# Two-layer latent and context backbone with mixers and product-key experts

A Trainium2 kernel in Tile, and a series of changes to it. Each change is traced through the code, then its result is given.

The kernel keeps a 512-token residual `xT` in SBUF and runs, per layer, a `mixer` (gated branches, pooling, attention) and a `peer` expert stage. The expert stage weights a dense pass over all expert rows by retrieved gates and reads some tokens' rows with indirect DMAs on Pool. Weights arrive by DMA as fp32, `load_split` makes an F32R high part and a remainder, and three matmul products accumulate in PSUM. A `Background` object interleaves generator jobs, such as context work, gathers and modulation columns, with the foreground at each `Weights.take`. Recorded tile dependencies and the slot counts of each tag order the engines, and inside `peer` Pool also follows program order.

## The inputs

The reference program's inputs, by name, type and shape:

~~~text
x: float32 [1, 512, 1024]
c: float32 [1, 1024]
ctx: float32 [1, 256, 1024]
c_ctx: float32 [1024]
w_mod: float32 [2, 1024, 6144]
b_mod: float32 [2, 6144]
g_mix: float32 [2, 1024]
g_ffn: float32 [2, 1024]
w_in: float32 [2, 1024, 4608]
attn_sink: float32 [2, 8]
pool_w: float32 [2, 4, 64, 64]
pool_scale: float32 [2, 256]
sgu_w: float32 [2, 4, 128, 128]
sgu_b: float32 [2, 4, 128]
w_br_attn: float32 [2, 512, 1024]
w_br_pool: float32 [2, 256, 1024]
w_br_sgu: float32 [2, 256, 1024]
w_out: float32 [2, 1024, 1024]
peer_wq: float32 [2, 1024, 2048]
peer_subkeys: float32 [2, 8, 2, 128, 128]
peer_u: float32 [2, 16384, 1024]
peer_v: float32 [2, 16384, 1024]
g_final: float32 [1024]
~~~

## The kernel

This version passes the check below. Parts that the changes do not touch are left out, as marked.

~~~python
from contextlib import ExitStack
import numpy as np
import concourse.bass as bass
import concourse.tile as tile
from concourse import mybir
from concourse._compat import with_exitstack
F32 = mybir.dt.float32
F32R = mybir.dt.float32r
F16 = mybir.dt.float16
I32 = mybir.dt.int32
U32 = mybir.dt.uint32
AF = mybir.ActivationFunctionType
ALU = mybir.AluOpType
AX = mybir.AxisListType
PSUM = bass.MemoryType.PSUM
DRAM = bass.MemoryType.DRAM
P = 128
D = 1024
NCH = D // P
SEQ = 512
CTX = 256
DEPTH = 2
EPS = 1e-6
NEG = -1e30
FLOW = -3.0e38
NM = 48
NEXP = P * P
SHUF = [(i + 16) % 32 for i in range(32)]
SLOTS = 128
NCAND = 136
GT = 32
GI = 4
GATHERED = (0, 128)
BRANCHES = ((2, "wbrS", 2), (1, "wbrP", 2), (0, "wbrA", 4))
RESIDENT = (40, 48)
RAW = ((3, 3), (3, 3))
class Background:
# ... lines 38 to 41 left out
    def add(self, gen, rate):
        job = [gen, rate, 0.0]
        self.jobs.append(job)
        return job
    def step(self, job):
        self.busy = True
        if next(job[0], self) is self:
            self.jobs.remove(job)
        self.busy = False
    def tick(self):
        if self.busy:
            return
        for job in list(self.jobs):
            job[2] += job[1]
            while job[2] >= 1.0 and job in self.jobs:
                job[2] -= 1.0
                self.step(job)
    def drain(self, job):
        while job in self.jobs:
            self.step(job)
@with_exitstack
def tile_backbone(ctx: ExitStack, tc: tile.TileContext, A, out):
    nc = tc.nc
    pe, dve, act, pool, sp = nc.tensor, nc.vector, nc.scalar, nc.gpsimd, nc.sync
    cp = ctx.enter_context(tc.tile_pool(name="const", bufs=1))
    dr = ctx.enter_context(tc.tile_pool(name="scratch", bufs=1, space=DRAM))
    bg = Background()
    A["vf"] = A["v"].rearrange("l i j d -> (l i j) d")
    def const(name, shape, dt, src):
        t = cp.tile(shape, dt, name=name)
        sp.dma_start(t, src)
        return t
    ident = const("ident", [P, P], F32, A["k_ident"])
    identR = cp.tile([P, P], F32R, name="identR")
    dve.tensor_copy(identR, ident)
    mask = cp.tile([P, 384], F32R, name="mask")
    with tc.tile_pool(name="tmp", bufs=1) as tmp:
        mask32 = tmp.tile([P, 384], F32, name="mask32")
        sp.dma_start(mask32, A["k_mask"])
        dve.tensor_copy(mask, mask32)
    io2 = cp.tile([P, P, 2], F16, name="io2")
    pool.iota(io2, pattern=[[1, P], [0, 2]], base=0, channel_multiplier=0, allow_small_or_imprecise_dtypes=True)
    io8 = cp.tile([P, 16, 8], F16, name="io8")
    pool.iota(io8, pattern=[[1, 16], [0, 8]], base=0, channel_multiplier=0, allow_small_or_imprecise_dtypes=True)
    ones = cp.tile([P, 1], F32, name="ones")
    dve.memset(ones, 1.0)
    onesR = cp.tile([P, P], F32R, name="onesR")
    dve.tensor_copy(onesR, ones.to_broadcast([P, P]))
    xT = cp.tile([P, NCH, SEQ], F32, name="xT")
    kcz = cp.tile([P, 2, 2, CTX], F32R, name="kcz")
    dve.memset(kcz.rearrange("p a b t -> p (a b t)").bitcast(F32), 0.0)
    vc = cp.tile([P, 2, P], F32, name="vc")
    gains = const("gains", [P, 5, NCH], F32, A["gains"])
    mod = [cp.tile([P, 2, NM], F32, name=f"mod{l}") for l in range(DEPTH)]
    bm = const("bm", [P, DEPTH, NM], F32, A["bmod"])
    cD = dr.tile([P, NCH, CTX], F32, name="cD")
    ctx_right = ExitStack()
    def load_silu(pl):
        silu = pl.tile([P, 2, D], F32, name="silu", tag="silu", bufs=1)
# ... lines 101 to 104 left out
    def mod_cols(pl, tag, bufs, silu, l, o, conds):
        w = pl.tile([P, D], F32, name="wm", tag=tag, bufs=bufs)
        sp.dma_start(w, A["wmodT"][l, o])
        for cd in conds:
            j = w if cd == conds[-1] else pl.tile([P, D], F32, name="mj", tag="mj", bufs=1)
# ... lines 110 to 121 left out
    def mods_pe(pl, ps, l, conds):
        for g in range(4):
            o = 8 + 2 * g
            w = pl.tile([P, NCH, 256], F32, name="wmn", tag="wmn", bufs=2)
            sp.dma_start(w, A["wmodN"][g])
            p = ps.tile([P, 256], F32, name="pmod", tag="mm")
            for c in range(NCH):
                pe.matmul(p[:2], conds[:, c], w[:, c], start=c == 0, stop=c == NCH - 1)
            r = pl.tile([2, 256], F32, name="rmod", tag="rmod", bufs=2)
            act.copy(r, p[:2])
            t = ps.tile([P, 2, 2], F32, name="tmod", tag="po", bufs=1)
# ... lines 133 to 144 left out
    def raw_pool(es, bufs, parts=2):
        rawp[:] = [es.enter_context(tc.tile_pool(name="wr", bufs=1)), bufs, parts]
# ... lines 147 to 152 left out
    def load_split(src, n, own):
        raw = rawp[0].tile([P, n], F32, name="wraw", tag="wraw", bufs=rawp[1])
        sp.dma_start(raw, src)
        hp_, bufs = (own, 1) if own else (rawp[0], rawp[2])
        hi = hp_.tile([P, n], F32R, name="whi", tag="whi", bufs=bufs)
        lo = hp_.tile([P, n], F32R, name="wlo", tag="wlo", bufs=bufs)
        act.copy(hi, raw)
        sub_engine().tensor_tensor(lo, raw, hi.bitcast(F32), op=ALU.subtract)
        return hi, lo
    class Weights:
        def __init__(self, srcs, ahead=1, own=None):
            self.srcs = list(srcs)
            self.own = own
            self.ahead = ahead
            self.first = True
            self.ready = [load_split(*self.srcs.pop(0), own) for _ in range(ahead)]
        def take(self):
            if self.first:
                bg.tick()
            while self.srcs and len(self.ready) <= self.ahead:
                self.ready.append(load_split(*self.srcs.pop(0), self.own))
            got = self.ready.pop(0)
            if not self.first:
                bg.tick()
            return got
    def split(hi, lo, src):
        act.copy(hi, src)
        dve.tensor_tensor(lo, src, hi.bitcast(F32), op=ALU.subtract)
    def mm3(ps, wh, wl, xh, xl):
        n = len(wh)
        for i in range(n):
            pe.matmul(ps, wh[i], xh[i], start=i == 0, stop=False)
            pe.matmul(ps, wh[i], xl[i], start=False, stop=False)
        for i in range(n):
            pe.matmul(ps, wl[i], xh[i], start=False, stop=i == n - 1)
    def chunks(t, n=NCH, w=P):
        return [t[:, i * w:(i + 1) * w] for i in range(n)]
    def rsqrt(r, v, wk, n):
        y = wk.tile([P, n], F32, name="nr", tag="nr", bufs=2)
        t = wk.tile([P, n], F32, name="nt", tag="nt", bufs=2)
# ... lines 193 to 198 left out
    class Norm:
        def __init__(self, name, T, v, wk, tags, bufs):
            self.nb = T // P
            self.T, self.v, self.wk, self.tags, self.bufs = T, v[:, :self.nb], wk, tags, bufs
            self.r = cp.tile([P, self.nb], F32, name=f"rms{name}")
            self.n = 0
            self.sums = []
        def add(self, x):
            i = self.n % 4
            q = self.wk.tile([P, self.T], F32, name="nsq", tag=self.tags[i > 0], bufs=self.bufs[i > 0])
            act.activation(q, x, AF.Square)
            if i == 0:
                self.sums.append(q)
            elif self.n < NCH - 1:
                (dve if self.n > 3 else pool).tensor_tensor(self.sums[-1], self.sums[-1], q, op=ALU.add)
            else:
                self.sums.append(q)
            self.n += 1
            if self.n == NCH - 1:
                dve.tensor_tensor(self.sums[1], self.sums[1], self.sums[0], op=ALU.add)
            if self.n == NCH:
                for i in (1, 2):
                    for b in range(self.nb):
                        pe.matmul(self.v[:, b:b + 1], self.sums[i][:, b * P:(b + 1) * P], ones, start=i == 1 and b == 0,
                                  stop=i == 2 and b == self.nb - 1)
                dve.tensor_scalar(self.r, self.v, 1.0 / D, EPS, op0=ALU.mult, op1=ALU.add)
                rsqrt(self.r, self.r, self.wk, self.nb)
    def norm(name, x, T, wk, ps, tags, bufs):
        n = Norm(name, T, ps.tile([P, 512], F32, name="nv", tag="mm"), wk, tags, bufs)
        for c in x:
            n.add(c)
        return n.r
    def rstd_bc(r, T, wk, ps, nt):
        nb = T // P
        rh = wk.tile([P, nb], F32R, name="nrh", tag="nrh", bufs=1)
        rl = wk.tile([P, nb], F32, name="nrl", tag="nrl", bufs=1)
        dve.tensor_copy(rh, r)
        dve.tensor_tensor(rl, r, rh.bitcast(F32), op=ALU.subtract)
        dh, dl = (wk.tile([P, nb, P], F32R, name="ndg", tag="at", bufs=nt) for _ in range(2))
        for b in range(nb):
            dve.tensor_scalar(dh[:, b], ident, rh.bitcast(F32)[:, b:b + 1], None, op0=ALU.mult)
            act.mul(dl[:, b], ident, rl[:, b:b + 1])
        bc = ps.tile([P, T], F32, name="nbc", tag="mm")
        pe.matmul(bc, onesR, dh.rearrange("p b t -> p (b t)"), start=True, stop=False)
        pe.matmul(bc, onesR, dl.rearrange("p b t -> p (b t)"), start=False, stop=True)
        return bc
    def modulate(x, T, r, m, base, hp, wk, ps, nt, into=None):
        bc = rstd_bc(r, T, wk, ps, nt)
        h = None
        if into is None:
            h = hp.tile([P, 2, NCH, T], F32R, name="h", tag="h", bufs=1)
            into = parts(h)
        for c in range(NCH):
            t = wk.tile([P, T], F32, name="nx", tag="at", bufs=nt)
            dve.scalar_tensor_tensor(t, x[c], m[:, base + 8 + c:base + 9 + c], bc, op0=ALU.mult, op1=ALU.mult)
            sh = m[:, base + c:base + c + 1]
            if c % 4 == 1:
                act.activation(t, t, AF.Identity, bias=sh)
                act.copy(into[0][c], t)
                pool.tensor_tensor(into[1][c], t, into[0][c].bitcast(F32), op=ALU.subtract)
            else:
                act.activation(into[0][c], t, AF.Identity, bias=sh)
                dve.scalar_tensor_tensor(into[1][c], t, sh, into[0][c].bitcast(F32), op0=ALU.add, op1=ALU.subtract)
        return h
    def parts(h):
        return [h[:, 0, c] for c in range(NCH)], [h[:, 1, c] for c in range(NCH)]
    def proj(ps, ws, hh, hl, T):
        wh, wl = ws.take()
        p = ps.tile([P, T], F32, name="pj", tag="mm")
        mm3(p, chunks(wh), chunks(wl), hh, hl)
        return p
    def zero_padded(kz, src):
        for k in range(2):
            r = slice(64 * k, 64 * k + 64)
            split(kz[r, k, 0], kz[r, k, 1], src[r])
    def values(ps, l, hh, hl, nb, vN, gv):
        nv = P if gv is None else 384
        pt = []
        for _ in range(nb // 2):
            pc = ps.tile([P, 1024], F32, name="pvv", tag="pc", bufs=2)
            pt += [pc[:, :nv], pc[:, 512:512 + nv]]
        for c2 in range(NCH // 2):
            cc = slice(2 * c2, 2 * c2 + 2)
            raw = rawp[0].tile([P, 2, nv], F32, name="wvr", tag="wraw", bufs=rawp[1])
            sp.dma_start(raw, A["wvs"][l][:, cc, :nv])
            wh = rawp[0].tile([P, 2, nv], F32R, name="wvh", tag="whi", bufs=rawp[2])
            wl = rawp[0].tile([P, 2, nv], F32R, name="wvl", tag="wlo", bufs=rawp[2])
            split(wh, wl, raw)
            for k in range(2):
                c = 2 * c2 + k
                for b in range(nb):
                    s = slice(b * P, (b + 1) * P)
                    pe.matmul(pt[b], hh[c][:, s], wh[:, k], start=c == 0, stop=False)
                    pe.matmul(pt[b], hl[c][:, s], wh[:, k], start=False, stop=False)
                    pe.matmul(pt[b], hh[c][:, s], wl[:, k], start=False, stop=c == NCH - 1)
        for b in range(nb):
            act.copy(vN[:, b], pt[b][:, :P])
            if gv is not None:
                act.activation(gv[:, b], pt[b][:, P:], AF.Gelu_apprx_tanh)
    def ctx_keys_values(l, x, pk, ps):
        h = pk.tile([P, 2, NCH, CTX], F32R, name="hc")
        hh, hl = parts(h)
        r = norm("c1", x, CTX, pk, ps, ("nsum", "nsq"), (2, 2))
        yield
        modulate(x, CTX, r, mod[l][:, 1], 0, None, pk, ps, 3, into=(hh, hl))
        yield
        kc = pk.tile([P, CTX], F32, name="kc")
        act.copy(kc, proj(ps, Weights([(A["winT"][l, 0], D)]), hh, hl, CTX))
        zero_padded(kcz, kc)
        yield
        values(ps, l, hh, hl, 2, vc, None)
    def mixer(l, x, r, lat, ps, start=None, settle=None, clear=None, after_attention=None, finish=None):
        T = SEQ if lat else CTX
        nb = T // P
        m = mod[l][:, 0 if lat else 1]
        with ExitStack() as es:
            raw_pool(es, 3, 2 if lat else 3)
            pl = es.enter_context(tc.tile_pool(name="mx", bufs=1))
            NAT = 4
            h = modulate([x[:, c] for c in range(NCH)], T, r, m, 0, pl, pl, ps, NAT)
            hh, hl = parts(h)
            if start is not None:
                start(pl, ps)
            def wbr(br, wn, nk):
# ... lines 323 to 327 left out
            vN = pl.tile([P, nb, P], F32, name="vN") if lat else vc
            uv = pl.tile([P, 2, 2 * T], F32, name="uv", tag="yF")
# ... lines 330 to 334 left out
            vs = pl.tile([P, nb], F32, name="vs")
            for b in range(nb):
                j = pl.tile([P, 256], F32, name="vj", tag="rs", bufs=2)
# ... lines 338 to 343 left out
            sw = pl.tile([P, 4, P], F32, name="sw")
            sp.dma_start(sw, A["sguT"][l])
            sb = pl.tile([P, 2, P], F32, name="sb")
            for i in range(2):
                for k in range(2):
                    sp.dma_start(sb[64 * k:64 * k + 64, i], bass.AP(
                        tensor=A["sgub"].tensor, offset=A["sgub"].offset + (l * 4 + 2 * i + k) * P, ap=[[0, 64], [1, P]]))
            pw = pl.tile([P, 2, P], F32, name="pw")
            dve.memset(pw, 0.0)
            for i in range(2):
                for k in range(2):
                    sp.dma_start(pw[64 * k:64 * k + 64, i, 64 * k:64 * k + 64], A["poolw"][l, 2 * i + k])
            psc = pl.tile([P, 2], F32, name="psc")
            sp.dma_start(psc, A["pscale"][l])
            W = T + 16
            means = []
            for i in range(2):
                z = pl.tile([P, W], F32, name="z", tag="at", bufs=NAT)
                pool.memset(z[:, :8], 0.0)
                pool.memset(z[:, 8 + T:], 0.0)
                act.copy(z[:, 8:8 + T], proj(ps, ws, hh, hl, T))
                inv = pl.tile([P, T], F32, name="inv", tag="tt", bufs=3)
                sp.dma_start(inv, A["k_invl" if lat else "k_invc"][:, i])
                prev, s = z, 1
                for lev in range(2 * i + 2):
                    nxt = pl.tile([P, W], F32, name="zw", tag="at", bufs=NAT)
                    part = slice(0, P)
                    if lev == 2 * i + 1:
                        pool.tensor_copy(nxt[:64], prev[:64])
# ... lines 373 to 382 left out
                d = pl.tile([P, T], F32, name="pd", tag="rs", bufs=2)
# ... lines 384 to 386 left out
            ys = pl.tile([P, 2, 2, T], F32R, name="ys", tag="ys")
            for i in range(2):
                p = ps.tile([P, nb, P], F32, name="pm", tag="mm")
# ... lines 390 to 393 left out
                t = pl.tile([P, T], F32, name="yt", tag="tt", bufs=3)
# ... lines 395 to 397 left out
            mg = pl.tile([P, NCH, T], F32, name="mg", tag="mg", bufs=1)
            mr = []
            def branch(br, wn, nk):
                if br == 0:
                    yh = pl.tile([P, 4, T], F32R, name="yh", tag="yp")
                    yl = pl.tile([P, 4, T], F32R, name="yl", tag="ys")
# ... lines 404 to 409 left out
                for o in range(NCH):
                    pg = proj(ps, ws, hh, hl, T)
                    th = pl.tile([P, T], F32, name="th", tag="tt", bufs=3)
                    act.activation(th, pg, AF.Tanh, scale=0.5)
                    wh, wl = ws.take()
                    pb = ps.tile([P, T], F32, name="pb", tag="mm")
# ... lines 416 to 418 left out
                    else:
                        t = pl.tile([P, T], F32, name="mt", tag="tt", bufs=3)
                        dve.scalar_tensor_tensor(t, th, 1.0, pb, op0=ALU.add, op1=ALU.mult)
                        (pool if br == 1 or o < 6 else dve).tensor_tensor(mg[:, o], mg[:, o], t, op=ALU.add)
                        if br == 0:
                            split(mr[0][o], mr[1][o], mg[:, o])
                    yield
            def whole(steps):
                for _ in steps:
                    pass
            whole(branch(*BRANCHES[0]))
            if settle is not None:
                settle()
            yp = pl.tile([P, 2, 2, T], F32R, name="yp", tag="yp")
            for i in range(2):
                p = ps.tile([P, T], F32, name="pp", tag="mm")
                pe.matmul(p, pw[:, i], means[i], start=True, stop=True)
                t = pl.tile([P, T], F32, name="pt", tag="tt", bufs=3)
                act.mul(t, p, psc[:, i:i + 1])
                split(yp[:, 0, i], yp[:, 1, i], t)
            second = branch(*BRANCHES[1])
            if clear is not None:
                clear()
            ea = ExitStack()
            at = ea.enter_context(tc.tile_pool(name="att", bufs=1))
            if lat:
                cos = at.tile([P, T], F32, name="cos")
                sp.dma_start(cos, A["k_cos"])
                sin = at.tile([P, T], F32, name="sin")
                sp.dma_start(sin, A["k_sin"])
            def rope(t):
                s = pl.tile([P, T], F32, name="rs", tag="rs", bufs=2)
# ... lines 451 to 454 left out
            kT = at.tile([P, T], F32, name="kT", tag="qT", bufs=2)
            act.copy(kT, proj(ps, ws, hh, hl, T))
            if lat:
                rope(kT)
                kz = at.tile([P, 2, 2, T], F32R, name="kz")
# ... lines 460 to 463 left out
            sk = at.tile([P, 8], F32, name="sk")
            sp.dma_start(sk, bass.AP(tensor=A["sink"].tensor, offset=A["sink"].offset + l * 8, ap=[[0, P], [1, 8]]))
            nsk = at.tile([P, 8], F32, name="nsk")
            dve.tensor_scalar(nsk, sk, -1.0, None, op0=ALU.mult)
            yF = pl.tile([P, 4, T], F32, name="yF", tag="yF")
            def scores(qs2, g, b):
# ... lines 470 to 475 left out
                for kv in range(2):
                    hd = 4 * kv + g
                    s = pl.tile([P, nw + CTX], F32, name="s", tag="at", bufs=NAT)
                    st = at.tile([P, 4], F32, name="st", tag="st", bufs=6)
                    pc = ps.tile([P, 1024], F32, name="pc", tag="pc", bufs=2)
# ... lines 481 to 496 left out
                    dg = at.tile([P, P], F32, name="dg", tag="dg", bufs=4)
# ... lines 498 to 500 left out
            def weigh(po, pr, segs, qs):
                for n0 in range(0, len(segs), 2):
                    sg = segs[n0:n0 + 2]
                    pt = ps.tile([P, 2, 2, P], F32, name="ptp", tag="mm")
# ... lines 505 to 508 left out
                    sT = pl.tile([P, 2, 2, P], F32, name="sT", tag="rs", bufs=2)
# ... lines 510 to 521 left out
            for g in range(4):
                q = at.tile([P, T], F32, name="qT", tag="qT", bufs=2)
# ... lines 524 to 526 left out
                qs2 = at.tile([P, 2, T], F32R, name="qs2", tag="qs2", bufs=2)
                split(qs2[:, 0], qs2[:, 1], q)
                finish_block()
                po = ps.tile([P, T], F32, name="po", tag="po", bufs=1)
# ... lines 531 to 541 left out
            mp = es.enter_context(tc.tile_pool(name="mr", bufs=1))
            for n in range(2):
                mr.append([mp.tile([P, T], F32R, name=f"mr{n}{o}") for o in range(NCH - 1)]
                          + [pl.tile([P, T], F32R, name="mr", tag="at", bufs=NAT)])
            whole(branch(*BRANCHES[2]))
            mh, ml = mr
            nr = Norm(f"f{l}{int(lat)}", T, ps.tile([P, T], F32, name="nv", tag="po", bufs=1), pl, ("rs", "tt"), (2, 3))
            for o in range(NCH):
                wh, wl = ws.take()
                p = ps.tile([P, T], F32, name="pw_", tag="mm")
# ... lines 552 to 557 left out
    def retrieval(pk, ps, l, h, T, R, sc, nsc, own=None):
        nb = T // P
        hh, hl = parts(h)
        R += [dict(sf=pk.tile([P, 2, 16, 8], F16, name=f"sf{b}"), ts=pk.tile([P, 16, 8], F32, name=f"ts{b}"),
                  tp=pk.tile([P, 16, 8], U32, name=f"tp{b}"), si=pk.tile([P, 2, 16, 8], U32, name=f"si{b}")) for b in range(nb)]
        ws = Weights([(A["wq"][l, n], D) for n in range(16)], 0, own)
        for hd in range(8):
            sbk = pk.tile([P, 2, P], F32, name="sbk", tag="sbk", bufs=2)
            sp.dma_start(sbk, A["subk"][l][:, 2 * hd:2 * hd + 2])
            sv = [pk.tile([P, 2, 16], F32, name="sv", tag=f"sv{b}", bufs=2) for b in range(nb)]
            for p_ in range(2):
                wh, wl = ws.take()
                pq = ps.tile([P, T], F32, name="pq", tag="mm")
                mm3(pq, chunks(wh), chunks(wl), hh, hl)
                q = pk.tile([P, T], F32, name="q", tag="q", bufs=2)
                act.copy(q, pq)
                s = ps.tile([P, nb, P], F32, name="sc", tag=sc, bufs=nsc)
                for b in range(nb):
                    pe.matmul(s[:, b], q[:, b * P:(b + 1) * P], sbk[:, p_], start=True, stop=True)
                for b in range(nb):
                    s2 = pk.tile([P, P], F32, name="s2", tag="s2", bufs=2)
                    si = R[b]["si"][:, p_, :, hd]
                    v = sv[b][:, p_]
                    dve.max(v[:, 0:8], s[:, b])
                    dve.max_index(si[:, 0:8], v[:, 0:8], s[:, b])
                    dve.match_replace(s2, in_to_replace=v[:, 0:8], in_values=s[:, b], imm_value=FLOW)
                    dve.max(v[:, 8:16], s2)
                    dve.max_index(si[:, 8:16], v[:, 8:16], s2)
                if p_ == 0:
                    yield
            for b in range(nb):
                cand = pk.tile([P, NCAND], F32, name="cand", tag="cand", bufs=2)
                v1, v2 = sv[b][:, 0], sv[b][:, 1]
                dve.tensor_tensor(cand[:, :P].rearrange("p (a b) -> p a b", a=8),
                                  v1[:, 0:8].unsqueeze(2).to_broadcast([P, 8, 16]),
                                  v2[:, None, :].to_broadcast([P, 8, 16]), op=ALU.add)
                dve.tensor_scalar(cand[:, P:], v1[:, 8:16], v2[:, 0:1], None, op0=ALU.add)
                c2 = pk.tile([P, NCAND], F32, name="c2", tag="c2", bufs=2)
                ts, tp = R[b]["ts"][:, :, hd], R[b]["tp"][:, :, hd]
                dve.max(ts[:, 0:8], cand)
                dve.max_index(tp[:, 0:8], ts[:, 0:8], cand)
                dve.match_replace(c2, in_to_replace=ts[:, 0:8], in_values=cand, imm_value=FLOW)
                dve.max(ts[:, 8:16], c2)
                dve.max_index(tp[:, 8:16], ts[:, 8:16], c2)
            yield
    def experts(pk, r, nk=16):
        def sm(name, dt=F32, bufs=1):
            return pk.tile([P, SLOTS], dt, name=name, tag=name, bufs=bufs)
        tp = r["tp"].rearrange("p k h -> p (k h)").bitcast(I32)
        hi_i, lo_i = sm("hi_i", I32), sm("lo_i", I32)
        dve.tensor_scalar(hi_i, tp, 4, None, op0=ALU.arith_shift_right)
        dve.tensor_scalar(lo_i, tp, 15, None, op0=ALU.bitwise_and)
        hf, lf, ge = sm("hf"), sm("lf"), sm("ge")
        dve.tensor_copy(hf, hi_i)
        dve.tensor_copy(lf, lo_i)
        dve.scalar_tensor_tensor(ge, hf, 8.0, lf, op0=ALU.is_ge, op1=ALU.mult)
        a_, b_ = sm("a_", F16), sm("b_", F16)
        dve.tensor_tensor(a_, hf, ge, op=ALU.add)
        dve.tensor_tensor(b_, lf, ge, op=ALU.subtract)
        dve.tensor_copy(r["sf"], r["si"])
        res = []
        for n, (pos, nm) in enumerate(((a_, "ri"), (b_, "rj"))):
            t = sm(nm)
            for k0 in range(0, 16, nk):
                ks = slice(k0, k0 + nk)
                oh = pk.tile([P, nk, 16, 8], F16, name="loh", tag="loh", bufs=1)
                dve.tensor_tensor(oh, pos.rearrange("p (k h) -> p k h", k=16)[:, ks, None, :].to_broadcast([P, nk, 16, 8]),
                                  io8[:, None].to_broadcast([P, nk, 16, 8]), op=ALU.is_equal)
                dve.tensor_tensor(oh, oh, r["sf"][:, n][:, None].to_broadcast([P, nk, 16, 8]), op=ALU.mult)
                for w in (8, 4, 2):
                    dve.tensor_tensor(oh[:, :, :w], oh[:, :, :w], oh[:, :, w:2 * w], op=ALU.add)
                dve.tensor_tensor(t.rearrange("p (k h) -> p k h", k=16)[:, ks], oh[:, :, 0], oh[:, :, 1], op=ALU.add)
            res.append(t)
        e = sm("e")
        e3 = e.rearrange("p (k h) -> p k h", k=16)
        dve.tensor_tensor(e3, r["ts"], r["ts"][:, 0:1].to_broadcast([P, 16, 8]), op=ALU.subtract)
        act.activation(e, e, AF.Exp)
        z = pk.tile([P, 8], F32, name="zz", tag="zz", bufs=2)
        dve.reduce_sum(z, e.rearrange("p (k h) -> p h k", k=16), axis=AX.X)
        dve.reciprocal(z, z)
        dve.tensor_tensor(e3, e3, z[:, None, :].to_broadcast([P, 16, 8]), op=ALU.mult)
        return res[0], res[1], e
    gp = ctx.enter_context(tc.tile_pool(name="gat", bufs=1))
    g4 = [None]
    NG4 = 4
    def gather_prepare(pk, ps, l, r, h, t0, n, slot, nk=16):
        ri, rj, e = experts(pk, r, nk)
        b = dict(n=n, t0=t0, hN=gp.tile([P, D], F32, name="hN", tag=f"hN{slot}"),
                 idx=gp.tile([P, SLOTS], I32, name="idx", tag=f"idx{slot}"),
                 gate=gp.tile([P, SLOTS], F32, name="gate", tag=f"gate{slot}"), dots=gp.tile([P, SLOTS], F32, name="dots", tag="dots"))
        f = pk.tile([P, SLOTS], F32, name="f", tag="hf", bufs=1)
        dve.tensor_scalar(f, ri, float(P), float(l * NEXP), op0=ALU.mult, op1=ALU.add)
        dve.tensor_tensor(b["idx"], f, rj, op=ALU.add)
        dve.tensor_copy(b["gate"], e)
        for half in range(2):
            pt = ps.tile([P, 4, P], F32, name="ph", tag="mm")
            for k in range(4):
                c = 4 * half + k
                pe.matmul(pt[:, k], h[:, 0, c, t0:t0 + P], identR, start=True, stop=False)
                pe.matmul(pt[:, k], h[:, 1, c, t0:t0 + P], identR, start=False, stop=True)
            act.copy(b["hN"][:, half * 512:half * 512 + 512], pt.rearrange("p k d -> p (k d)"))
        return (ri, rj, e), b
    def gather(blocks, wait):
        def rows(table, b, s):
            g = g4[0].tile([P, D], F32, name="g4", tag="g4", bufs=NG4)[:b["n"]]
            pool.indirect_dma_start(out=g, out_offset=None, in_=A[table],
                                    in_offset=bass.IndirectOffsetOnAxis(ap=b["idx"][:b["n"], s:s + 1], axis=0))
            return g
        lag = NG4 - 2
        for _ in range(wait):
            yield
        for b in blocks:
            hN, dots, gate = (b[k][:b["n"]] for k in ("hN", "dots", "gate"))
            for table in ("u", "vf"):
                got = [rows(table, b, s) for s in range(lag)]
                for s in range(SLOTS):
                    if s + lag < SLOTS:
                        got.append(rows(table, b, s + lag))
                    g = got.pop(0)
                    w = gate[:, s:s + 1]
                    if table == "u":
                        ins = dve.tensor_tensor_reduce(out=g, in0=g, in1=hN, op0=ALU.mult, op1=ALU.add, scale=1.0, scalar=0.0,
                                                 accum_out=dots[:, s:s + 1])
                    elif s == 0:
                        ins = dve.tensor_scalar(hN, g, w, None, op0=ALU.mult)
                    else:
                        ins = dve.scalar_tensor_tensor(hN, g, w, hN, op0=ALU.mult, op1=ALU.add)
                    if bg.in_order:
                        tc.keep_in_program_order(ins)
                    yield
                if table == "u":
                    act.activation(dots, dots, AF.Gelu_apprx_tanh)
                    dve.tensor_tensor(gate, dots, gate, op=ALU.mult)
    def gather_add(ps, tag, x, b, m):
        n, t0 = b["n"], b["t0"]
        for half in range(2):
            pt = ps.tile([P, 4, P], F32, name="ga", tag=tag)
            for k in range(4):
                pe.transpose(pt[:, k, :n], b["hN"][:n, (4 * half + k) * P:(4 * half + k + 1) * P], ident[:n, :n])
            for k in range(4):
                c = 4 * half + k
                xs = x[c][:, t0:t0 + n]
                dve.scalar_tensor_tensor(xs, pt[:, k, :n], m[:, 40 + c:41 + c], xs, op0=ALU.mult, op1=ALU.add)
    def peer(l, r, rates):
        n_g = GATHERED[l]
        T = SEQ - n_g
        x, m = xT, mod[l][:, 0]
        gd = dr.tile([T // GT, P // GI, P, GI, GT], F32, name=f"gd{l}")
        ad = dr.tile([P, P, T], F32, name=f"ad{l}")
        spilled = P - RESIDENT[l]
        blocks = []
        own = []
        def pace(r):
            for job in bg.jobs:
                job[1] = r
        pace(rates[0])
        turn[1] = 0.2
        kept = {}
        order = list(range(spilled, P)) + list(range(spilled))
        er = ExitStack()
        raw_pool(er, *RAW[l])
        ws = Weights([(A["uT"][l, i], D) for i in range(P)] + [(A["v"][l, i], D) for i in order])
        with ExitStack() as es:
            pl = es.enter_context(tc.tile_pool(name="px", bufs=1))
            ps = es.enter_context(tc.tile_pool(name="pps", bufs=3, space=PSUM))
            with tc.tile_pool(name="pn", bufs=1) as pn:
                h = modulate([x[:, c] for c in range(NCH)], SEQ, r, m, 24, pl, pn, ps, 4)
            hh, hl = ([a[:, n_g:] for a in hs] for hs in parts(h))
            cols = pl.tile([P, 4, SEQ], F16, name="cols")
            def activations(*tiles):
                bg.busy = len(tiles) > 1
                w = [[chunks(t) for t in ws.take()] for _ in tiles]
                bg.busy = False
                pas = [ps.tile([P, T], F32, name="pa", tag="mm") for _ in tiles]
                if len(tiles) == 1:
                    mm3(pas[0], *w[0], hh, hl)
                else:
                    for c in range(NCH):
                        for pa, (wh, wl) in zip(pas, w):
                            pe.matmul(pa, wh[c], hh[c], start=c == 0, stop=False)
                            pe.matmul(pa, wh[c], hl[c], start=False, stop=False)
                            pe.matmul(pa, wl[c], hh[c], start=False, stop=c == NCH - 1)
                for a, pa in zip(tiles, pas):
                    act.activation(a, pa, AF.Gelu_apprx_tanh)
            with tc.tile_pool(name="pk", bufs=1) as pk, tc.tile_pool(name="pu", bufs=1) as pu:
                def gates(b, res):
                    pt = ps.tile([P, 3, P], F32, name="ptr", tag="sc", bufs=3)
# ... lines 745 to 748 left out
                    gf = pk.tile([P, P], F32, name="gf", tag="lf", bufs=1)
# ... lines 750 to 753 left out
                    for t0 in range(max(b * P, n_g), (b + 1) * P, 8):
                        td = t0 - n_g
                        if td % GT == 0:
                            gs = pu.tile([P, P, GT], F32, name="gs", tag="gs", bufs=2)
                        def oh(nm):
                            return pu.tile([P, 4, P, 2], F16, name=nm, tag=nm, bufs=2)
# ... lines 760 to 767 left out
                        for q in range(2):
                            pg = ps.tile([P, 4, P], F32, name="pg", tag="pg", bufs=2)
# ... lines 770 to 775 left out
                        if (td + 8) % GT == 0:
                            act.dma_start(gd[td // GT].rearrange("g p i t -> p g i t"), gs.rearrange("p (g i) t -> p g i t", i=GI))
                        yield
                def front():
                    R = []
                    yield from retrieval(pk, ps, l, h, SEQ, R, "sc", 3)
                    for b in range(SEQ // P):
                        n = min(n_g - b * P, P)
                        if n > 0:
                            res, blk = gather_prepare(pk, ps, l, R[b], h, b * P, n, b)
                            blocks.append(blk)
                            own.append(bg.add(gather([blk], 6), rates[1]))
                        else:
                            res = experts(pk, R[b])
                        if n < P:
                            yield from gates(b, res)
                steps = 16 + (T + P - 1) // P + T // 8
                fj = bg.add(front(), steps / (spilled - 2))
                for i in range(1, spilled):
                    new = [pu.tile([P, T], F32, name="a", tag="a", bufs=2) for _ in range(2 if i == 1 else 1)]
# ... lines 796 to 798 left out
                    if i == 40:
                        pace_ = [j for j in bg.jobs if j is not fj]
                        for j in pace_:
                            j[1] = rates[1]
                bg.drain(fj)
            ar = ctx_right.enter_context(tc.tile_pool(name=f"ar{l}", bufs=1, side="right"))
            ws.ahead = 2
            pace(rates[2])
            for i in range(spilled, P):
                kept[i] = ar.tile([P, T], F32, name=f"a{i}")
                activations(kept[i])
        with tc.tile_pool(name="vx", bufs=2) as vx, tc.tile_pool(name="vps", bufs=1, space=PSUM) as ps:
            pace(rates[3])
            turn[1] = 0.4
            full = [ps.tile([P, SEQ], F32, name=f"acc{c}") for c in range(NCH)]
            acc = [a[:, n_g:] for a in full]
            g = [None]
            def weighted(n):
                i = order[n]
                if n % GI == 0:
                    g[0] = vx.tile([P, T // GT, GI, GT], F32, name="g", tag="g")
                    sp.dma_start(g[0], gd[:, i // GI].rearrange("t p i s -> p t i s"))
                if i in kept:
                    a = kept[i]
                else:
                    a = vx.tile([P, T], F32, name="a2", tag="a2", bufs=3)
                    sp.dma_start(a, ad[i])
                w = vx.tile([P, T], F32, name="w", tag="w")
                dve.tensor_tensor(w.rearrange("p (t s) -> p t s", s=GT), a.rearrange("p (t s) -> p t s", s=GT),
                                  g[0][:, :, i % GI], op=ALU.mult)
                ah = vx.tile([P, T], F32R, name="ah", tag="ah", bufs=3)
                al = vx.tile([P, T], F32R, name="al", tag="al", bufs=3)
                split(ah, al, w)
                return ah, al
            def accumulate(c, n, ah, al, wh, wl):
                s = slice(c * P, (c + 1) * P)
                pe.matmul(acc[c], wh[:, s], ah, start=n == 0, stop=False)
                pe.matmul(acc[c], wh[:, s], al, start=False, stop=False)
                pe.matmul(acc[c], wl[:, s], ah, start=False, stop=n == P - 1 and not blocks)
            ready = weighted(0)
            ends = []
            for n in range(P):
                ah, al = ready
                if n + 1 < P:
                    ready = weighted(n + 1)
                wh, wl = ws.take()
                if n >= P - 3:
                    ends.append((n, ah, al, wh, wl))
                    continue
                for c in range(NCH):
                    accumulate(c, n, ah, al, wh, wl)
            for job in own:
                bg.drain(job)
            for c in range(NCH):
                for e in ends:
                    accumulate(c, *e)
                for b in blocks:
                    pe.matmul(full[c][:, b["t0"]:b["t0"] + b["n"]], b["hN"][:b["n"], c * P:(c + 1) * P], ident[:b["n"], :b["n"]],
                              start=False, stop=True)
                dve.scalar_tensor_tensor(x[:, c], full[c], m[:, 40 + c:41 + c], x[:, c], op0=ALU.mult, op1=ALU.add)
                if c == 0:
                    nr = Norm(f"m{l}", SEQ, full[0], vx, ("w", "a2"), (2, 3))
                nr.add(x[:, c])
        er.close()
        ctx_right.close()
        return nr.r
    cblocks = []
    right = ExitStack()
    hp = right.enter_context(tc.tile_pool(name="hc", bufs=1, side="right"))
    cx = ExitStack()
    cxp = cx.enter_context(tc.tile_pool(name="cx", bufs=1, side="right"))
    cT = cxp.tile([P, NCH, CTX], F32, name="cT")
    sp.dma_start(cT, A["ctxT"])
    eh = ExitStack()
    mps = eh.enter_context(tc.tile_pool(name="mps", bufs=3, space=PSUM))
    with tc.tile_pool(name="m0", bufs=1) as m0:
        conds = m0.tile([P, NCH, 2], F32, name="conds")
# ... lines 876 to 878 left out
        with tc.tile_pool(name="m1", bufs=1, side="right") as m1:
# ... lines 880 to 889 left out
        def rest_of_mods(pl, ps):
            mj.append(bg.add(mods(m0, "wm", 3, silu, 0, range(16, NM), (1, 0)), 1.0))
        def second_layer(pl, ps):
            rx.append(norm("x0", [xT[:, c] for c in range(NCH)], SEQ, m0, ps, ("nsum", "nsq"), (2, 2)))
            bg.drain(mj.pop())
            mj.append(bg.add(mods(m0, "wm", 3, silu, 1, range(16), (1, 0)), 1.5))
        def rest(pl, ps, nt):
            for job in mj:
                bg.drain(job)
        rc = norm("c0", [cT[:, c] for c in range(NCH)], CTX, m0, mps, ("nsum", "nsq"), (2, 2))
        rc = mixer(0, cT, rc, False, mps, start=rest_of_mods, after_attention=second_layer, finish=rest)
    sp.dma_start(cD, cT)
    def context_experts(ps):
        h = modulate([cT[:, c] for c in range(NCH)], CTX, rc, mod[0][:, 1], 24, hp, cxp, ps, 3)
        cx.close()
        yield
        pk = right.enter_context(tc.tile_pool(name="pkc", bufs=1, side="right"))
        R = []
        yield from retrieval(pk, ps, 0, h, CTX, R, "po", 1, pk)
        for b in range(2):
            cblocks.append(gather_prepare(pk, ps, 0, R[b], h, b * P, P, b, 8)[1])
            yield
    jobs = []
    def find_experts(pl, ps):
        jobs.append(bg.add(context_experts(ps), 1.5))
    def gather_experts():
        bg.drain(jobs.pop())
        right.close()
        g4[0] = ctx.enter_context(tc.tile_pool(name="g4", bufs=1, side="right"))
        jobs.append(bg.add(gather(cblocks, 6), 1.8))
    turn[1] = 0.4
    def faster(pl, ps):
        jobs[0][1] = 2.6
    r = mixer(0, xT, rx[0], True, mps, start=find_experts, clear=gather_experts, after_attention=faster)
    eh.close()
    with tc.manual_schedule(engines={mybir.EngineType.Pool}):
        r = peer(0, r, (2.0, 1.6, 2.2, 1.6))
    kv = ExitStack()
    def context_after(pl, pk, ps):
        c1 = pl.tile([P, NCH, CTX], F32, name="c1", tag="yp")
        sp.dma_start(c1, cD)
        xs = [c1[:, c] for c in range(NCH)]
        for b in range(2):
            gather_add(ps, "mm", xs, cblocks[b], mod[0][:, 1])
            yield
        yield from ctx_keys_values(1, xs, pk, ps)
    def second_context(pl, ps):
        bg.drain(jobs.pop())
        pk = kv.enter_context(tc.tile_pool(name="kvc", bufs=1))
        jobs.append(bg.add(context_after(pl, pk, ps), 1.0))
    def context_done():
        bg.drain(jobs.pop())
        kv.close()
        cols_in_order[0] = True
        silu = gp.tile([P, 1, D], F32, name="silu", tag="hN1")
        sp.dma_start(silu, bass.AP(tensor=A["cond"].tensor, offset=A["cond"].offset, ap=[[0, P], [1, D]]))
        act.activation(silu, silu, AF.Silu)
        jobs.append(bg.add(mods(g4[0], "g4", NG4, silu, 1, range(16, NM), (0,)), 1.5))
    def all_mods(pl, ps):
        bg.drain(jobs.pop())
    jobs[0][1] = 3.5
    with tc.tile_pool(name="mps", bufs=3, space=PSUM) as mps:
        r = mixer(1, xT, r, True, mps, start=second_context, settle=context_done, after_attention=all_mods)
    with tc.manual_schedule(engines={mybir.EngineType.Pool}):
        r = peer(1, r, (0, 1.2, 1.2, 1.0))
    with tc.tile_pool(name="fin", bufs=1) as pf, tc.tile_pool(name="fps", bufs=1, space=PSUM) as ps:
        bc = rstd_bc(r, SEQ, pf, ps, 4)
        for c in range(NCH):
            o = pf.tile([P, SEQ], F32, name="o", tag="o", bufs=NCH)
            dve.scalar_tensor_tensor(o, xT[:, c], gains[:, 4, c:c + 1], bc, op0=ALU.mult, op1=ALU.mult)
            sp.dma_start(out[:, c], o)
def _layout(inputs):
    def a(n):
        return np.asarray(inputs[n])
    def cols(v):
        return v.reshape(-1, P).T
# ... lines 966 to 968 left out
    L = DEPTH
# ... lines 970 to 1004 left out
    r["k_cos"] = np.tile(np.stack([cos, cos], 2).reshape(SEQ, 64).T, (2, 1))
    r["k_sin"] = np.tile(np.stack([-sin, sin], 2).reshape(SEQ, 64).T, (2, 1))
# ... lines 1007 to 1014 left out
def kernel(**inputs):
# ... lines 1016 to 1019 left out
    aps = {k[3:-5]: nc.dram_tensor(k, v.shape, mybir.dt.from_np(v.dtype), kind="ExternalInput").ap() for k, v in arrays.items()}
    out = nc.dram_tensor("out_0_dram", (P, NCH, SEQ), F32, kind="ExternalOutput").ap()
# ... lines 1022 to 1027 left out
~~~

## The check

Each version is built for the chip and then run in the instruction-level simulator with its race detector on. The run must end, and the outputs must be finite and agree with the reference within bounds. A version can fail by a data race (a PSUM bank conflict among them), a semaphore race, a deadlock, NaN or inf, wrong values, a read of memory that it has not written, or a refusal by the build. The simulator fills memory that was never written with NaN and refuses most reads of bytes that still belong to an earlier tile. Tile gives a tile its slot at its first write; tiles of one tag take their slots in the order in which the code first writes them, while other ready work may be reordered; a deadlock over slots is found when the kernel is built.

## Change 1, to the kernel above

~~~diff
--- before.py
+++ after.py
@@ -60,7 +60,7 @@
         while job in self.jobs:
             self.step(job)
 @with_exitstack
-def tile_backbone(ctx: ExitStack, tc: tile.TileContext, A, out):
+def tile_backbone(ctx: ExitStack, tc: tile.TileContext, A, out, dbg=None):
     nc = tc.nc
     pe, dve, act, pool, sp = nc.tensor, nc.vector, nc.scalar, nc.gpsimd, nc.sync
     cp = ctx.enter_context(tc.tile_pool(name="const", bufs=1))
@@ -164,16 +164,12 @@
             self.srcs = list(srcs)
             self.own = own
             self.ahead = ahead
-            self.first = True
             self.ready = [load_split(*self.srcs.pop(0), own) for _ in range(ahead)]
         def take(self):
-            if self.first:
-                bg.tick()
             while self.srcs and len(self.ready) <= self.ahead:
                 self.ready.append(load_split(*self.srcs.pop(0), self.own))
             got = self.ready.pop(0)
-            if not self.first:
-                bg.tick()
+            bg.tick()
             return got
     def split(hi, lo, src):
         act.copy(hi, src)
@@ -657,15 +653,13 @@
                 pe.matmul(pt[:, k], h[:, 1, c, t0:t0 + P], identR, start=False, stop=True)
             act.copy(b["hN"][:, half * 512:half * 512 + 512], pt.rearrange("p k d -> p (k d)"))
         return (ri, rj, e), b
-    def gather(blocks, wait):
+    def gather(blocks):
         def rows(table, b, s):
             g = g4[0].tile([P, D], F32, name="g4", tag="g4", bufs=NG4)[:b["n"]]
             pool.indirect_dma_start(out=g, out_offset=None, in_=A[table],
                                     in_offset=bass.IndirectOffsetOnAxis(ap=b["idx"][:b["n"], s:s + 1], axis=0))
             return g
         lag = NG4 - 2
-        for _ in range(wait):
-            yield
         for b in blocks:
             hN, dots, gate = (b[k][:b["n"]] for k in ("hN", "dots", "gate"))
             for table in ("u", "vf"):
@@ -711,7 +705,6 @@
             for job in bg.jobs:
                 job[1] = r
         pace(rates[0])
-        turn[1] = 0.2
         kept = {}
         order = list(range(spilled, P)) + list(range(spilled))
         er = ExitStack()
@@ -784,7 +777,7 @@
                         if n > 0:
                             res, blk = gather_prepare(pk, ps, l, R[b], h, b * P, n, b)
                             blocks.append(blk)
-                            own.append(bg.add(gather([blk], 6), rates[1]))
+                            own.append(bg.add(gather([blk]), rates[1]))
                         else:
                             res = experts(pk, R[b])
                         if n < P:
@@ -809,7 +802,6 @@
                 activations(kept[i])
         with tc.tile_pool(name="vx", bufs=2) as vx, tc.tile_pool(name="vps", bufs=1, space=PSUM) as ps:
             pace(rates[3])
-            turn[1] = 0.4
             full = [ps.tile([P, SEQ], F32, name=f"acc{c}") for c in range(NCH)]
             acc = [a[:, n_g:] for a in full]
             g = [None]
@@ -830,28 +822,20 @@
                 al = vx.tile([P, T], F32R, name="al", tag="al", bufs=3)
                 split(ah, al, w)
                 return ah, al
-            def accumulate(c, n, ah, al, wh, wl):
-                s = slice(c * P, (c + 1) * P)
-                pe.matmul(acc[c], wh[:, s], ah, start=n == 0, stop=False)
-                pe.matmul(acc[c], wh[:, s], al, start=False, stop=False)
-                pe.matmul(acc[c], wl[:, s], ah, start=False, stop=n == P - 1 and not blocks)
             ready = weighted(0)
-            ends = []
             for n in range(P):
                 ah, al = ready
                 if n + 1 < P:
                     ready = weighted(n + 1)
                 wh, wl = ws.take()
-                if n >= P - 3:
-                    ends.append((n, ah, al, wh, wl))
-                    continue
                 for c in range(NCH):
-                    accumulate(c, n, ah, al, wh, wl)
+                    s = slice(c * P, (c + 1) * P)
+                    pe.matmul(acc[c], wh[:, s], ah, start=n == 0, stop=False)
+                    pe.matmul(acc[c], wh[:, s], al, start=False, stop=False)
+                    pe.matmul(acc[c], wl[:, s], ah, start=False, stop=n == P - 1 and not blocks)
             for job in own:
                 bg.drain(job)
             for c in range(NCH):
-                for e in ends:
-                    accumulate(c, *e)
                 for b in blocks:
                     pe.matmul(full[c][:, b["t0"]:b["t0"] + b["n"]], b["hN"][:b["n"], c * P:(c + 1) * P], ident[:b["n"], :b["n"]],
                               start=False, stop=True)
@@ -916,14 +900,19 @@
         bg.drain(jobs.pop())
         right.close()
         g4[0] = ctx.enter_context(tc.tile_pool(name="g4", bufs=1, side="right"))
-        jobs.append(bg.add(gather(cblocks, 6), 1.8))
+        jobs.append(bg.add(gather(cblocks), 1.8))
+    def dump(k):
+        if dbg is not None:
+            sp.dma_start(dbg[f"x{k}"], xT)
     turn[1] = 0.4
     def faster(pl, ps):
         jobs[0][1] = 2.6
     r = mixer(0, xT, rx[0], True, mps, start=find_experts, clear=gather_experts, after_attention=faster)
     eh.close()
+    dump(1)
     with tc.manual_schedule(engines={mybir.EngineType.Pool}):
         r = peer(0, r, (2.0, 1.6, 2.2, 1.6))
+    dump(2)
     kv = ExitStack()
     def context_after(pl, pk, ps):
         c1 = pl.tile([P, NCH, CTX], F32, name="c1", tag="yp")
@@ -950,8 +939,10 @@
     jobs[0][1] = 3.5
     with tc.tile_pool(name="mps", bufs=3, space=PSUM) as mps:
         r = mixer(1, xT, r, True, mps, start=second_context, settle=context_done, after_attention=all_mods)
+    dump(3)
     with tc.manual_schedule(engines={mybir.EngineType.Pool}):
         r = peer(1, r, (0, 1.2, 1.2, 1.0))
+    dump(4)
     with tc.tile_pool(name="fin", bufs=1) as pf, tc.tile_pool(name="fps", bufs=1, space=PSUM) as ps:
         bc = rstd_bc(r, SEQ, pf, ps, 4)
         for c in range(NCH):
~~~

The change moves `bg.tick()` in `Weights.take` after the pop, drops the gather's initial wait and `peer`'s `turn[1]` settings, folds the last three accumulations into the main loop, and adds an optional `dump`. Two things are to be checked: whether background loads of `whi`/`wlo` can get slots while `got` awaits its matmuls, and whether `mm` tiles' first-write order is compatible with those slot releases.

In the latent mixer, `raw_pool(es, 3, 2 if lat else 3)` gives `whi` two slots. `take` now fills `ready` to two entries, pops `got`, and then calls `bg.tick()`. Both slots are then held, and the matmuls that read `got` are not yet coded. In `mixer(1, ...)` the step of `ctx_keys_values` after `modulate` builds `Weights([(A["winT"][l, 0], D)])` without `own`, so its `act.copy(hi, raw)` needs a third `whi` slot. It must wait for `got`.

That step's `proj` first writes an `mm` tile with matmuls that read the waiting `whi`. The foreground then multiplies `got` into a fresh `mm` tile, whose first write is coded later and so must follow the background's. The circle closes: background `whi` waits for `got`, `got` for the foreground `mm` tile, that tile for the background `mm` tile, and that one for the background `whi`.

The stalled copy keeps its `wraw` slot. The next foreground load and the first `wvr` of `values` take the other two, so the second `wvr` starves as well.

Verdict: it deadlocks.

Result: the version deadlocked.

~~~text
DeadlockException: Deadlock detected!
Tile wm_23779 (needed by I-23780, InstDMACopy from kernel.py::107) is waiting for a slot of tag 'g4' of pool 'g4' (bufs=4); all of that tag's slots are held by wm_23644, wm_23696, wm_23699, wm_23743.
Tile whi_23134 (needed by I-23136, InstTensorCopy from kernel.py::159) is waiting for a slot of tag 'whi' (without tag= or offset=, a tile's tag is its name) of pool 'wr' (bufs=2); all of that tag's slots are held by whi_22997, whi_23127.
Tile wvr_23220 (needed by I-23221, InstDMACopy from kernel.py::279) is waiting for a slot of tag 'wraw' of pool 'wr' (bufs=3); all of that tag's slots are held by wraw_23132, wraw_23195, wvr_23202.
If the tiles on a line above must be live at the same time, raise bufs= for their tag or give some of them another tag.
  line 1013, in kernel: with tile.TileContext(nc) as tc:
~~~

## Change 2, to the kernel above

~~~diff
--- before.py
+++ after.py
@@ -664,8 +664,6 @@
                                     in_offset=bass.IndirectOffsetOnAxis(ap=b["idx"][:b["n"], s:s + 1], axis=0))
             return g
         lag = NG4 - 2
-        for _ in range(wait):
-            yield
         for b in blocks:
             hN, dots, gate = (b[k][:b["n"]] for k in ("hN", "dots", "gate"))
             for table in ("u", "vf"):
@@ -711,7 +709,6 @@
             for job in bg.jobs:
                 job[1] = r
         pace(rates[0])
-        turn[1] = 0.2
         kept = {}
         order = list(range(spilled, P)) + list(range(spilled))
         er = ExitStack()
~~~

The change removes the idle yields at the start of `gather`, leaving its `wait` parameter unused, and drops `turn[1] = 0.2` at the start of `peer`. Two things are to be checked: whether the first `indirect_dma_start` is ordered after the writes of `idx` and the release of the bytes under `g4`, and whether Pool's program order in `peer` never puts a gather before work it depends on.

The removed yields emitted no instruction. In `gather_experts`, `bg.drain(jobs.pop())` finishes coding `context_experts`, including `dve.tensor_tensor(b["idx"], f, rj, op=ALU.add)`, and `right.close()` ends the pools on that side before the `g4` pool opens there. In `peer`, `gather_prepare` likewise writes `idx` before `bg.add(gather([blk], 6), rates[1])`. The first `indirect_dma_start` names `idx` as its offset and `g4` as its output, so its recorded waits cover writers and readers that are all coded earlier.

`peer` keeps Pool in program order. With `lag` 2, `got` holds at most two unread tiles when another of the four `g4` slots is written, and every older tile's VectorE reader is already coded. A Pool subtraction waits for its raw DMA, its `hi` copy and one of three `wlo` slots; before any load at most two `wlo` tiles still await matmuls, counting `ready`, a held pair member and `ahead = 2`. The 0.4 set before the latent mixer stays in force, but any share gives only waits that point back in code, so no circle forms.

Verdict: it passes the check.

Result: the version passed the check.

## Change 3, to the kernel above

~~~diff
--- before.py
+++ after.py
@@ -809,7 +809,6 @@
                 activations(kept[i])
         with tc.tile_pool(name="vx", bufs=2) as vx, tc.tile_pool(name="vps", bufs=1, space=PSUM) as ps:
             pace(rates[3])
-            turn[1] = 0.4
             full = [ps.tile([P, SEQ], F32, name=f"acc{c}") for c in range(NCH)]
             acc = [a[:, n_g:] for a in full]
             g = [None]
~~~

The change removes `turn[1] = 0.4` from the second half of `peer`, so the value set at its start stays in force for later calls of `sub_engine`. Two things are to be checked: whether every `wlo` is complete before its matmuls whichever engine does the subtraction, and whether Pool's program order of subtractions and gathers lets every `wraw`, `wlo` and `g4` slot be released.

`sub_engine().tensor_tensor(lo, raw, hi.bitcast(F32), op=ALU.subtract)` writes the whole of `lo`, and `raw`, `hi` and `lo` are all SBUF tiles. `mm3`, `activations` and `accumulate` read that same `lo` as `wl`, so each matmul that reads it carries a recorded wait on the subtraction. The Trainium skill's GPSIMD Engine Reference says a Pool instruction completes when all eight cores have finished and their writes have landed. A wait on it therefore covers all 128 partitions, and one on VectorE's instruction does the same.

The 0.2 now also governs the rest of `peer`, `mixer(1, ...)` and the second `peer`. With `ahead = 2`, two `ready` entries are unread when a load takes the third `wlo` slot; the three kept in `ends` fill three slots when no source is left. Each `wraw` is released by the copy and subtraction coded in its own `load_split`. Before a gather at most two of four `g4` tiles are unread. In `mixer(1, ...)`, `bg.tick()` precedes the load, with one `ready` entry unread of two slots. Every wait on Pool points to earlier code, whatever the share.

Verdict: it passes the check.

Result: the version passed the check.

## Change 4, on top of change 2

~~~diff
--- before.py
+++ after.py
@@ -60,7 +60,7 @@
         while job in self.jobs:
             self.step(job)
 @with_exitstack
-def tile_backbone(ctx: ExitStack, tc: tile.TileContext, A, out):
+def tile_backbone(ctx: ExitStack, tc: tile.TileContext, A, out, dbg=None):
     nc = tc.nc
     pe, dve, act, pool, sp = nc.tensor, nc.vector, nc.scalar, nc.gpsimd, nc.sync
     cp = ctx.enter_context(tc.tile_pool(name="const", bufs=1))
@@ -657,7 +657,7 @@
                 pe.matmul(pt[:, k], h[:, 1, c, t0:t0 + P], identR, start=False, stop=True)
             act.copy(b["hN"][:, half * 512:half * 512 + 512], pt.rearrange("p k d -> p (k d)"))
         return (ri, rj, e), b
-    def gather(blocks, wait):
+    def gather(blocks):
         def rows(table, b, s):
             g = g4[0].tile([P, D], F32, name="g4", tag="g4", bufs=NG4)[:b["n"]]
             pool.indirect_dma_start(out=g, out_offset=None, in_=A[table],
@@ -781,7 +781,7 @@
                         if n > 0:
                             res, blk = gather_prepare(pk, ps, l, R[b], h, b * P, n, b)
                             blocks.append(blk)
-                            own.append(bg.add(gather([blk], 6), rates[1]))
+                            own.append(bg.add(gather([blk]), rates[1]))
                         else:
                             res = experts(pk, R[b])
                         if n < P:
@@ -806,7 +806,6 @@
                 activations(kept[i])
         with tc.tile_pool(name="vx", bufs=2) as vx, tc.tile_pool(name="vps", bufs=1, space=PSUM) as ps:
             pace(rates[3])
-            turn[1] = 0.4
             full = [ps.tile([P, SEQ], F32, name=f"acc{c}") for c in range(NCH)]
             acc = [a[:, n_g:] for a in full]
             g = [None]
@@ -827,28 +826,20 @@
                 al = vx.tile([P, T], F32R, name="al", tag="al", bufs=3)
                 split(ah, al, w)
                 return ah, al
-            def accumulate(c, n, ah, al, wh, wl):
-                s = slice(c * P, (c + 1) * P)
-                pe.matmul(acc[c], wh[:, s], ah, start=n == 0, stop=False)
-                pe.matmul(acc[c], wh[:, s], al, start=False, stop=False)
-                pe.matmul(acc[c], wl[:, s], ah, start=False, stop=n == P - 1 and not blocks)
             ready = weighted(0)
-            ends = []
             for n in range(P):
                 ah, al = ready
                 if n + 1 < P:
                     ready = weighted(n + 1)
                 wh, wl = ws.take()
-                if n >= P - 3:
-                    ends.append((n, ah, al, wh, wl))
-                    continue
                 for c in range(NCH):
-                    accumulate(c, n, ah, al, wh, wl)
+                    s = slice(c * P, (c + 1) * P)
+                    pe.matmul(acc[c], wh[:, s], ah, start=n == 0, stop=False)
+                    pe.matmul(acc[c], wh[:, s], al, start=False, stop=False)
+                    pe.matmul(acc[c], wl[:, s], ah, start=False, stop=n == P - 1 and not blocks)
             for job in own:
                 bg.drain(job)
             for c in range(NCH):
-                for e in ends:
-                    accumulate(c, *e)
                 for b in blocks:
                     pe.matmul(full[c][:, b["t0"]:b["t0"] + b["n"]], b["hN"][:b["n"], c * P:(c + 1) * P], ident[:b["n"], :b["n"]],
                               start=False, stop=True)
@@ -913,7 +904,10 @@
         bg.drain(jobs.pop())
         right.close()
         g4[0] = ctx.enter_context(tc.tile_pool(name="g4", bufs=1, side="right"))
-        jobs.append(bg.add(gather(cblocks, 6), 1.8))
+        jobs.append(bg.add(gather(cblocks), 1.8))
+    def dump(k):
+        if dbg is not None:
+            sp.dma_start(dbg[f"x{k}"], xT)
     turn[1] = 0.4
     def faster(pl, ps):
         jobs[0][1] = 2.6
~~~

The change drops `gather`'s `wait` parameter and the later `turn[1] = 0.4`, accumulates the last three weight tiles inside the main loop before draining `own`, and adds an uncalled `dump` and a `dbg` parameter. Two things are to be checked: whether the `blocks` matmuls with `start=False` find correct written-bits in `full`, and whether Pool's order lets every `wlo`, `ah`, `al` and `g4` slot be released.

`full[c]` holds 512 fp32 values per partition, 2048 bytes, one bank. In layer 1 `n_g` is 128, so `acc[c]` covers columns 128 to 511 and the `blocks` matmul columns 0 to 127. The Trainium skill's PSUM page says a first matmul clears the written-bits of its whole bank on the quadrants it writes. The `n == 0` matmul writes 128 partitions, and later loop matmuls never touch columns 0 to 127. The `blocks` matmul, coded after `n == 127` and after `own` is drained, finds clear bits, overwrites, and carries `stop=True` before VectorE reads. In layer 0 `blocks` is empty and `n == P - 1` stops.

Each iteration codes `weighted(n + 1)` with one `ah`, `al` pair unread, two of three slots. `take` then leaves at most `got` plus two `ready` entries, three of three `wlo` slots, and `got`'s 24 matmuls are coded before the next load. With `lag` 2 a gather finds at most two unread tiles in four `g4` slots. Pool in program order thus waits only for earlier code. Both callers of `gather` pass one argument, and `dump` is never called.

Verdict: it passes the check.

Result: the version passed the check.

## Change 5, on top of change 4

~~~diff
--- before.py
+++ after.py
@@ -164,16 +164,12 @@
             self.srcs = list(srcs)
             self.own = own
             self.ahead = ahead
-            self.first = True
             self.ready = [load_split(*self.srcs.pop(0), own) for _ in range(ahead)]
         def take(self):
-            if self.first:
-                bg.tick()
             while self.srcs and len(self.ready) <= self.ahead:
                 self.ready.append(load_split(*self.srcs.pop(0), self.own))
             got = self.ready.pop(0)
-            if not self.first:
-                bg.tick()
+            bg.tick()
             return got
     def split(hi, lo, src):
         act.copy(hi, src)
@@ -295,19 +291,15 @@
             act.copy(vN[:, b], pt[b][:, :P])
             if gv is not None:
                 act.activation(gv[:, b], pt[b][:, P:], AF.Gelu_apprx_tanh)
-    def ctx_keys_values(l, x, pk, ps):
-        h = pk.tile([P, 2, NCH, CTX], F32R, name="hc")
+    def ctx_keys_values(l, x, pl, ps, nt):
+        h = pl.tile([P, 2, NCH, CTX], F32R, name="hc", tag="mg", bufs=1)
         hh, hl = parts(h)
-        r = norm("c1", x, CTX, pk, ps, ("nsum", "nsq"), (2, 2))
-        yield
-        modulate(x, CTX, r, mod[l][:, 1], 0, None, pk, ps, 3, into=(hh, hl))
-        yield
-        kc = pk.tile([P, CTX], F32, name="kc")
+        modulate(x, CTX, norm("c1", x, CTX, pl, ps, ("rs", "tt"), (2, 3)), mod[l][:, 1], 0, None, pl, ps, nt, into=(hh, hl))
+        kc = pl.tile([P, CTX], F32, name="kc", tag="rs", bufs=2)
         act.copy(kc, proj(ps, Weights([(A["winT"][l, 0], D)]), hh, hl, CTX))
         zero_padded(kcz, kc)
-        yield
         values(ps, l, hh, hl, 2, vc, None)
-    def mixer(l, x, r, lat, ps, start=None, settle=None, clear=None, after_attention=None, finish=None):
+    def mixer(l, x, r, lat, ps, start=None, clear=None, after_attention=None, finish=None):
         T = SEQ if lat else CTX
         nb = T // P
         m = mod[l][:, 0 if lat else 1]
@@ -355,6 +347,7 @@
                     sp.dma_start(pw[64 * k:64 * k + 64, i, 64 * k:64 * k + 64], A["poolw"][l, 2 * i + k])
             psc = pl.tile([P, 2], F32, name="psc")
             sp.dma_start(psc, A["pscale"][l])
+            yp = pl.tile([P, 2, 2, T], F32R, name="yp", tag="yp")
             W = T + 16
             means = []
             for i in range(2):
@@ -427,9 +420,6 @@
                 for _ in steps:
                     pass
             whole(branch(*BRANCHES[0]))
-            if settle is not None:
-                settle()
-            yp = pl.tile([P, 2, 2, T], F32R, name="yp", tag="yp")
             for i in range(2):
                 p = ps.tile([P, T], F32, name="pp", tag="mm")
                 pe.matmul(p, pw[:, i], means[i], start=True, stop=True)
@@ -887,19 +877,19 @@
         rc = norm("c0", [cT[:, c] for c in range(NCH)], CTX, m0, mps, ("nsum", "nsq"), (2, 2))
         rc = mixer(0, cT, rc, False, mps, start=rest_of_mods, after_attention=second_layer, finish=rest)
     sp.dma_start(cD, cT)
-    def context_experts(ps):
-        h = modulate([cT[:, c] for c in range(NCH)], CTX, rc, mod[0][:, 1], 24, hp, cxp, ps, 3)
-        cx.close()
-        yield
-        pk = right.enter_context(tc.tile_pool(name="pkc", bufs=1, side="right"))
+    hc = []
+    def context_experts(pk, ps):
         R = []
-        yield from retrieval(pk, ps, 0, h, CTX, R, "po", 1, pk)
+        yield from retrieval(pk, ps, 0, hc[0], CTX, R, "po", 1, pk)
         for b in range(2):
-            cblocks.append(gather_prepare(pk, ps, 0, R[b], h, b * P, P, b, 8)[1])
+            cblocks.append(gather_prepare(pk, ps, 0, R[b], hc[0], b * P, P, b, 8)[1])
             yield
     jobs = []
     def find_experts(pl, ps):
-        jobs.append(bg.add(context_experts(ps), 1.5))
+        hc.append(modulate([cT[:, c] for c in range(NCH)], CTX, rc, mod[0][:, 1], 24, hp, pl, ps, 4))
+        cx.close()
+        pk = right.enter_context(tc.tile_pool(name="pkc", bufs=1, side="right"))
+        jobs.append(bg.add(context_experts(pk, ps), 1.5))
     def gather_experts():
         bg.drain(jobs.pop())
         right.close()
@@ -913,24 +903,18 @@
         jobs[0][1] = 2.6
     r = mixer(0, xT, rx[0], True, mps, start=find_experts, clear=gather_experts, after_attention=faster)
     eh.close()
+    dump(1)
     with tc.manual_schedule(engines={mybir.EngineType.Pool}):
         r = peer(0, r, (2.0, 1.6, 2.2, 1.6))
-    kv = ExitStack()
-    def context_after(pl, pk, ps):
+    dump(2)
+    def second_context(pl, ps):
+        bg.drain(jobs.pop())
         c1 = pl.tile([P, NCH, CTX], F32, name="c1", tag="yp")
         sp.dma_start(c1, cD)
         xs = [c1[:, c] for c in range(NCH)]
         for b in range(2):
             gather_add(ps, "mm", xs, cblocks[b], mod[0][:, 1])
-            yield
-        yield from ctx_keys_values(1, xs, pk, ps)
-    def second_context(pl, ps):
-        bg.drain(jobs.pop())
-        pk = kv.enter_context(tc.tile_pool(name="kvc", bufs=1))
-        jobs.append(bg.add(context_after(pl, pk, ps), 1.0))
-    def context_done():
-        bg.drain(jobs.pop())
-        kv.close()
+        ctx_keys_values(1, xs, pl, ps, 4)
         cols_in_order[0] = True
         silu = gp.tile([P, 1, D], F32, name="silu", tag="hN1")
         sp.dma_start(silu, bass.AP(tensor=A["cond"].tensor, offset=A["cond"].offset, ap=[[0, P], [1, D]]))
@@ -940,9 +924,11 @@
         bg.drain(jobs.pop())
     jobs[0][1] = 3.5
     with tc.tile_pool(name="mps", bufs=3, space=PSUM) as mps:
-        r = mixer(1, xT, r, True, mps, start=second_context, settle=context_done, after_attention=all_mods)
+        r = mixer(1, xT, r, True, mps, start=second_context, after_attention=all_mods)
+    dump(3)
     with tc.manual_schedule(engines={mybir.EngineType.Pool}):
         r = peer(1, r, (0, 1.2, 1.2, 1.0))
+    dump(4)
     with tc.tile_pool(name="fin", bufs=1) as pf, tc.tile_pool(name="fps", bufs=1, space=PSUM) as ps:
         bc = rstd_bc(r, SEQ, pf, ps, 4)
         for c in range(NCH):
~~~

The change ticks after the pop in `Weights.take`, runs the second context's work and the `context_experts` modulate inline from `start` with tiles of `pl`, removes `settle`, and calls `dump`. Two things are to be checked: whether `hc` and `c1` are last read before `mg` and `yp` take their slots, and whether background loads find `whi`/`wlo` slots while `got` is held.

`second_context` runs whole inside `start`, before the mixer's first `take`, so its own `whi` and `wlo` loads meet no popped pair. The `hc` tile, tag `mg`, is last read by the matmuls of `values`; `mg` is created after `start` returns, so its first write is later in code. `c1`, tag `yp`, is last read by `modulate`. The earlier `yp = pl.tile(...)` call takes no slot; its first write is `split(yp[:, 0, i], yp[:, 1, i], t)`, after the first branch. `silu` follows the `gather_add` transposes that end `hN1`. All these waits point back.

After the pop, `got` and one `ready` entry hold two `whi` and two `wlo` slots. In the latent mixers the jobs need none of them: `retrieval` for the context passes `own=pk`, and `gather` and `mods` take `g4` slots. In `peer`, `front` loads with `ahead` 0 and takes the third of three, read by its own `mm3` before its next load. For `i == 1` two popped pairs and `ready` hold three, and `bg.busy` makes `tick` return. After `bg.drain(fj)`, `ahead = 2` fills three while only gathers remain. The unchanged caller leaves `dbg` at `None`, so `dump` emits nothing.

Verdict: it passes the check.

Result: the version passed the check.
